# A change to a kernel

A Trainium2 kernel in Tile. Each change is traced through the code before it is run; then its result is given, and at the end why.

## The inputs

From the reference program:

~~~python
D_MODEL = 1024
BATCH = 1
SEQ = 256
DEPTH = 2
D_MIX = 2 * D_MODEL
ATTN_HEAD_DIM = 128
N_ATTN_HEADS = D_MODEL // ATTN_HEAD_DIM
D_ATTN = N_ATTN_HEADS * ATTN_HEAD_DIM
MOBA_BLOCK = 256
MOBA_TOPK = 3
Q_BLOCK = 128
SSD_HEAD_DIM = 64
D_SSD = D_MIX - D_ATTN
N_SSD_HEADS = D_SSD // SSD_HEAD_DIM
SSD_GROUPS = 2
SSD_STATE = 128
SSD_CONV = 4
SSD_CHUNK = 256
D_CONV_CH = D_SSD + 2 * SSD_GROUPS * SSD_STATE
D_IN_PROJ = 4 * D_ATTN + D_SSD + D_CONV_CH + N_SSD_HEADS
SEQ_ALIGN = 256
EPS = 1e-6
kernel_name = "hymba_moba_ssd_hybrid"
_drawn_inputs = setup_inputs
def setup_inputs(seed: int = 0) -> dict:
    key = jax.random.key(seed)
    ks = jax.random.split(key, 13)
    f32 = jnp.float32
    x = jax.random.normal(ks[0], (BATCH, SEQ, D_MODEL), f32)
    ln_w = 1.0 + 0.01 * jax.random.normal(ks[1], (DEPTH, D_MODEL), f32)
    w_in = jax.random.normal(ks[2], (DEPTH, D_MODEL, D_IN_PROJ), f32) * D_MODEL ** -0.5
    q_norm_w = 1.0 + 0.01 * jax.random.normal(ks[3], (DEPTH, ATTN_HEAD_DIM), f32)
    k_norm_w = 1.0 + 0.01 * jax.random.normal(ks[4], (DEPTH, ATTN_HEAD_DIM), f32)
    conv_w = jax.random.normal(ks[5], (DEPTH, SSD_CONV, D_CONV_CH), f32) * SSD_CONV ** -0.5
    conv_b = 0.01 * jax.random.normal(ks[6], (DEPTH, D_CONV_CH), f32)
    dt0 = jnp.exp(jax.random.uniform(ks[7], (DEPTH, N_SSD_HEADS), f32,
                                     minval=float(np.log(1e-3)), maxval=float(np.log(1e-1))))
    dt_bias = dt0 + jnp.log(-jnp.expm1(-dt0))
    a_log = jnp.log(jax.random.uniform(ks[8], (DEPTH, N_SSD_HEADS), f32, minval=1.0, maxval=16.0))
    d_skip = 1.0 + 0.01 * jax.random.normal(ks[9], (DEPTH, N_SSD_HEADS), f32)
    ssd_norm_w = 1.0 + 0.01 * jax.random.normal(ks[10], (DEPTH, D_SSD), f32)
    w_out = jax.random.normal(ks[11], (DEPTH, D_MIX, D_MODEL), f32) * D_MIX ** -0.5
    return {"x": x, "ln_w": ln_w, "w_in": w_in, "q_norm_w": q_norm_w, "k_norm_w": k_norm_w,
            "conv_w": conv_w, "conv_b": conv_b, "dt_bias": dt_bias, "a_log": a_log,
            "d_skip": d_skip, "ssd_norm_w": ssd_norm_w, "w_out": w_out}
def setup_inputs(seed=0):
    import zlib
    import numpy as np
    out = dict(_drawn_inputs(seed))
    spreads = {}
    factors = {'ln_w': 4.343,
     'q_norm_w': 8.0,
     'k_norm_w': 8.0,
     'conv_b': 4.821,
     'd_skip': 8.0,
     'ssd_norm_w': 6.874}
    for name, (base, spread) in spreads.items():
        noise = np.random.default_rng([zlib.crc32(name.encode()), seed]).standard_normal(out[name].shape)
        drawn = base * np.exp(spread * noise) if base else spread * noise
        out[name] = __import__('jax').numpy.asarray(drawn.astype(out[name].dtype))
    for name, factor in factors.items():
        out[name] = (out[name] * factor).astype(out[name].dtype)
    return out
~~~

## The kernel

This version passes the check below.

~~~python
from contextlib import ExitStack
import numpy as np
import concourse.bass as bass
import concourse.tile as tile
from concourse import mybir
from concourse._compat import with_exitstack
F32 = mybir.dt.float32
F32R = mybir.dt.float32r
AF = mybir.ActivationFunctionType
ALU = mybir.AluOpType
AX = mybir.AxisListType
P = 128
S = 256
D = 1024
KT = D // P
NL = 2
NH = 8
NS = 16
NG = 2
EPS = 1e-6
NEG = -1.0e36
C_QN, C_KN, C_CW, C_CB, C_SW, C_DS, C_LN, C_DTB, C_AL = 0, 1, 2, 50, 62, 70, 78, 86, 102
NPAR = 118
V_W = (348, 348, 344)
CHUNKS = [(n, 0, 8, 512) for n in ("q0", "k0")]
CHUNKS += [("v%d" % i, 0, 8, V_W[i]) for i in range(3)]
CHUNKS += [(n, 0, 8, 512) for n in ("q1", "k1", "x2", "x0", "x1", "g0", "g1", "z0", "z1")]
CHUNKS += [("oa%d" % i, 0, 8, 512) for i in range(2)]
CHUNKS += [("ob%d" % i, 8, 2, 512) for i in range(2)]
CHUNKS += [("oc%d" % i, 10, 6, 512) for i in range(2)]
KR = 2
KS = 2
NB = 8
def w_size():
    return NL * sum(P * k * w for _, _, k, w in CHUNKS)
class Weights:
    def __init__(self, nc, raw_pool, wh_pool, wl_pool, w):
        self.nc, self.w = nc, w
        self.raw_pool, self.wh_pool, self.wl_pool = raw_pool, wh_pool, wl_pool
        self.loads, self.subs, self.index = [], [], {}
        off = 0
        for l in range(NL):
            for name, _, kt, wd in CHUNKS:
                self.index[(l, name)] = len(self.subs)
                for r in range(kt // KR):
                    for s in range(KR // KS):
                        self.subs.append((len(self.loads), s, wd))
                    self.loads.append((off, wd))
                    off += P * KR * wd
        self.nload = 0
        self.raw = {}
        self.parts = {}
        self.done = [False] * len(self.subs)
        self.freed = 0
        self.prepped = 0
    def load(self, upto):
        while self.nload <= min(upto, len(self.loads) - 1):
            off, wd = self.loads[self.nload]
            n = KR * wd
            t = self.raw_pool.tile([P, KR, 512], F32, tag="raw", name=f"raw{self.nload}")
            src = self.w[off:off + P * n].rearrange("(p k n) -> p k n", p=P, k=KR)
            self.nc.sync.dma_start(t[:, :, :wd], src)
            self.raw[self.nload] = t
            self.nload += 1
    def pump(self, upto=None):
        nc = self.nc
        upto = len(self.subs) if upto is None else upto
        while self.prepped < upto and self.prepped - self.freed < NB:
            i = self.prepped
            li, s, wd = self.subs[i]
            self.load(li + (RAWB - 1 if s == 0 else RAWB - 1))
            src = self.raw[li][:, s * KS:(s + 1) * KS, :wd]
            h = self.wh_pool.tile([P, KS, 512], F32R, tag="wh", name=f"wh{i}")
            lo = self.wl_pool.tile([P, KS, 512], F32R, tag="wl", name=f"wl{i}")
            nc.scalar.copy(h[:, :, :wd], src)
            sub = nc.gpsimd if i in ON_POOL else nc.vector
            sub.tensor_tensor(lo[:, :, :wd], src, h[:, :, :wd].bitcast(F32), ALU.subtract)
            self.parts[i] = (h, lo)
            if s == KR // KS - 1:
                del self.raw[li]
            self.prepped += 1
    def free(self, i):
        self.done[i] = True
        while self.freed < len(self.subs) and self.done[self.freed]:
            self.parts.pop(self.freed, None)
            self.freed += 1
RAWB = 4
WARM = 10
ON_POOL = (0, 4)
URGENT = 400
@with_exitstack
def hybrid_kernel(ctx: ExitStack, tc: tile.TileContext, x, par, w, out):
    nc = tc.nc
    act, dve, pool, pe = nc.scalar, nc.vector, nc.gpsimd, nc.tensor
    const = ctx.enter_context(tc.tile_pool(name="const", bufs=1))
    keep = ctx.enter_context(tc.tile_pool(name="keep", bufs=1))
    tmp = ctx.enter_context(tc.tile_pool(name="tmp", bufs=2))
    small = ctx.enter_context(tc.tile_pool(name="small", bufs=4))
    raw_pool = ctx.enter_context(tc.tile_pool(name="raw_pool", bufs=RAWB))
    wh_pool = ctx.enter_context(tc.tile_pool(name="wh_pool", bufs=NB))
    wl_pool = ctx.enter_context(tc.tile_pool(name="wl_pool", bufs=NB))
    dram = ctx.enter_context(tc.tile_pool(name="dram", bufs=2, space=bass.MemoryType.DRAM))
    ps_p = ctx.enter_context(tc.tile_pool(name="ps_p", bufs=4, space=bass.MemoryType.PSUM))
    ps_s = ctx.enter_context(tc.tile_pool(name="ps_s", bufs=4, space=bass.MemoryType.PSUM))
    def bank(name):
        return ps_s.tile([P, 512], F32, tag="ps_s", name=name)
    ws = Weights(nc, raw_pool, wh_pool, wl_pool, w)
    x_sb = [keep.tile([P, D], F32, tag=f"x{t}", name=f"x{t}") for t in range(2)]
    nc.sync.dma_start(x_sb[0][:, :512], x[0:P, :512])
    nc.sync.dma_start(x_sb[0][:, 512:], x[0:P, 512:])
    par_sb = const.tile([P, NL * NPAR], F32, name="par_sb")
    ws.load(0)
    nc.sync.dma_start(par_sb, par)
    ws.load(1)
    nc.sync.dma_start(x_sb[1], x[P:2 * P, :])
    ones = const.tile([P, P], F32, name="ones")
    dve.memset(ones, 1.0)
    warm = ps_s.tile([P, 512], F32, tag="ps_s", name="warm")
    for i in range(WARM):
        pe.matmul(warm[:, 0:P], ones, ones, start=(i == 0), stop=(i == WARM - 1))
    io = tmp.tile([P, 512], F32, tag="th", name="io")
    pool.iota(io, pattern=[[1, 512]], base=-256, channel_multiplier=-1,
              allow_small_or_imprecise_dtypes=True)
    ident = const.tile([P, P], F32, name="ident")
    dve.tensor_scalar(ident, io[:, 256:384], 0.0, None, ALU.is_equal)
    tri = const.tile([P, 384], F32, name="tri")
    dve.tensor_scalar(tri, io[:, 128:512], 0.0, None, ALU.is_ge)
    base = const.tile([P, 384], F32, name="base")
    dve.tensor_scalar(base[:, 0:128], io[:, 256:384], 0.0, NEG, ALU.is_gt, ALU.mult)
    dve.tensor_scalar(base[:, 128:384], io[:, 128:384], 0.0, NEG, ALU.is_gt, ALU.mult)
    dve.tensor_tensor(base[:, 0:128], base[:, 0:128], io[:, 256:384], ALU.add)
    dve.tensor_tensor(base[:, 128:384], base[:, 128:384], io[:, 128:384], ALU.add)
    mhalf = const.tile([P, 8], F32, name="mhalf")
    dve.memset(mhalf, -0.5)
    def rpow(o, i):
        n = i.shape[-1]
        pool.tensor_tensor(o, i, mhalf[:, :n], ALU.pow)
    def split(h, l, src):
        act.copy(h, src)
        dve.tensor_tensor(l, src, h.bitcast(F32), ALU.subtract)
    tasks = []
    now = [0]
    def resume(g):
        d = next(g, None)
        if d is not None:
            tasks.append((now[0] + d, g))
    def tick():
        now[0] += 1
        due = [z for z in tasks if z[0] <= now[0]]
        tasks[:] = [z for z in tasks if z[0] > now[0]]
        for _, g in due:
            resume(g)
    def drain():
        while tasks:
            tick()
    def mm_tokens(L, name, t, lh, ll, ps, start, stop, last, cols=None):
        i0 = ws.index[(L, name)]
        k0, kt, wd = next((k, n, c) for nm, k, n, c in CHUNKS if nm == name)
        ts = slice(t * P, (t + 1) * P)
        cs = slice(*(cols or (0, wd)))
        for s in range(kt // KS):
            ws.pump()
            wh, wl = ws.parts[i0 + s]
            for kk in range(KS):
                kl = k0 % KT + s * KS + kk
                first = start and s == 0 and kk == 0
                final = stop and s * KS + kk == kt - 1
                pe.matmul(ps[:, cs], lh[:, kl, ts], wh[:, kk, cs], start=first, stop=False)
                pe.matmul(ps[:, cs], ll[:, kl, ts], wh[:, kk, cs], start=False, stop=False)
                pe.matmul(ps[:, cs], lh[:, kl, ts], wl[:, kk, cs], start=False, stop=final)
            if last:
                ws.free(i0 + s)
            tick()
    def mm_pair(L, name, pr, lh, ll, ps, last):
        i0 = ws.index[(L, name)]
        for s in range(KT // KS):
            ws.pump()
            wh, wl = ws.parts[i0 + s]
            for kk in range(KS):
                k = s * KS + kk
                for c in range(2):
                    o = ps[:, c * S:(c + 1) * S]
                    cs = slice((pr * 2 + c) * P, (pr * 2 + c + 1) * P)
                    pe.matmul(o, wh[:, kk, cs], lh[:, k, :], start=(k == 0 and c == 0), stop=False)
                    pe.matmul(o, wh[:, kk, cs], ll[:, k, :], start=False, stop=False)
                    pe.matmul(o, wl[:, kk, cs], lh[:, k, :], start=False,
                              stop=(k == KT - 1 and c == 1))
            if last:
                ws.free(i0 + s)
            tick()
    def urgent():
        return tc.high_priority(offset=URGENT)
    def pre_norm(L, t, hT, lT, ms, wait, first=False):
        xs = x_sb[t]
        with urgent():
            me = small.tile([P, 1], F32, tag="me", name="me")
            dve.scalar_tensor_tensor(me, ms[:, 0:1], EPS, ms[:, 1:2], ALU.add, ALU.add)
            rs = small.tile([P, 1], F32, tag="rs", name="rs")
            rpow(rs, me)
            hn = tmp.tile([P, D], F32, tag="sq", name="hn", bufs=1)
            for half in range(2):
                cs = slice(half * 512, (half + 1) * 512)
                if half == 0:
                    dve.tensor_scalar(hn[:, cs], xs[:, cs], rs, None, ALU.mult)
                else:
                    act.activation(hn[:, cs], xs[:, cs], AF.Copy, scale=rs)
        yield wait
        hw = []
        with urgent():
            for half in range(2):
                tp = bank("tp")
                for j in range(4):
                    k = half * 4 + j
                    pe.transpose(tp[:, j * P:(j + 1) * P], hn[:, k * P:(k + 1) * P], ident)
                c0 = L * NPAR + C_LN + half * 4
                hw.append(tmp.tile([P, 4, P], F32, tag="xd", name="hw"))
                dve.tensor_tensor(hw[half], tp.rearrange("p (j n) -> p j n", j=4),
                                  par_sb[:, c0:c0 + 4].unsqueeze(2).to_broadcast([P, 4, P]),
                                  ALU.mult)
        if first:
            yield 0
        with urgent():
            for half in range(2):
                o = (slice(None), slice(half * 4, half * 4 + 4), slice(t * P, (t + 1) * P))
                act.copy(hT[o], hw[half])
            for half in range(2):
                o = (slice(None), slice(half * 4, half * 4 + 4), slice(t * P, (t + 1) * P))
                dve.tensor_tensor(lT[o], hw[half], hT[o].bitcast(F32), ALU.subtract)
    def square_sum(t, j, ms):
        with urgent():
            junk = tmp.tile([P, 512], F32, tag="th", name="junk")
            act.activation(junk, x_sb[t][:, j * 512:(j + 1) * 512], AF.Square, scale=1.0 / 32.0,
                           accum_out=ms[:, j:j + 1])
    def qk_post(L, ps, c, t, dst, col, a, b):
        sq = tmp.tile([P, 512], F32, tag="th", name="qsq")
        ss = small.tile([P, 4], F32, tag="ss", name="ss")
        for j in range(4):
            js = slice(j * P, (j + 1) * P)
            act.activation(sq[:, js], ps[:, js], AF.Square, accum_out=ss[:, j:j + 1])
        se = small.tile([P, 4], F32, tag="se", name="se")
        dve.tensor_scalar(se, ss, a, b, ALU.mult, ALU.add)
        rr = small.tile([P, 4], F32, tag="rr", name="rr")
        rpow(rr, se)
        qn = tmp.tile([P, 512], F32, tag="cv", name="qn")
        dve.tensor_tensor(qn.rearrange("p (h d) -> p h d", h=4),
                          ps.rearrange("p (h d) -> p h d", h=4),
                          rr.unsqueeze(2).to_broadcast([P, 4, P]), ALU.mult)
        yield 4
        tp = bank("qtp")
        for j in range(4):
            pe.transpose(tp[:, j * P:(j + 1) * P], qn[:, j * P:(j + 1) * P], ident)
        act.activation(dst[:, 4 * c:4 * c + 4, t * P:(t + 1) * P],
                       tp.rearrange("p (h n) -> p h n", h=4), AF.Copy,
                       scale=par_sb[:, L * NPAR + col:L * NPAR + col + 1])
    def attn_head(h, qT, kT, v_sb, aT, wait):
        yield wait
        sp = bank("sp")
        pe.matmul(sp[:, 0:128], qT[:, h, 0:128], kT[:, h, 0:128], start=True, stop=True)
        pe.matmul(sp[:, 128:384], qT[:, h, 128:256], kT[:, h, :], start=True, stop=True)
        sc = tmp.tile([P, 384], F32, tag="sc", name="sc")
        dve.scalar_tensor_tensor(sc, base, 2.0 ** -(h + 1), sp[:, 0:384], ALU.mult, ALU.add)
        mx = small.tile([P, 2], F32, tag="mx", name="mx")
        dve.tensor_reduce(mx[:, 0:1], sc[:, 0:128], AX.X, ALU.max, negate=True)
        dve.tensor_reduce(mx[:, 1:2], sc[:, 128:384], AX.X, ALU.max, negate=True)
        sm = small.tile([P, 2], F32, tag="sm", name="sm")
        act.activation(sc[:, 0:128], sc[:, 0:128], AF.Exp, bias=mx[:, 0:1], accum_out=sm[:, 0:1])
        act.activation(sc[:, 128:384], sc[:, 128:384], AF.Exp, bias=mx[:, 1:2],
                       accum_out=sm[:, 1:2])
        ri = small.tile([P, 2], F32, tag="ri", name="ri")
        dve.reciprocal(ri, sm)
        dve.tensor_scalar(sc[:, 0:128], sc[:, 0:128], ri[:, 0:1], None, ALU.mult)
        dve.tensor_scalar(sc[:, 128:384], sc[:, 128:384], ri[:, 1:2], None, ALU.mult)
        yield 5
        pp = bank("pp")
        for j in range(3):
            pe.transpose(pp[:, j * P:(j + 1) * P], sc[:, j * P:(j + 1) * P], ident)
        pT = tmp.tile([P, 384], F32, tag="pT", name="pT")
        act.copy(pT, pp[:, 0:384])
        yield 2
        po = bank("po")
        hs = slice(h * P, (h + 1) * P)
        pe.matmul(po[:, 0:256], v_sb[:, 0, hs], pT[:, 0:256], start=True, stop=False)
        pe.matmul(po[:, 128:256], v_sb[:, 1, hs], pT[:, 256:384], start=False, stop=True)
        act.copy(aT[:, h, :], po[:, 0:256])
    def decay(L, dtr, dt, dth, ac, nac, cb):
        pc = L * NPAR
        def sm_tile(name):
            return small.tile([P, 2, NS], F32, tag=name, name=name, bufs=1)
        ab, e1, zd, z2, pl, da = (sm_tile(n) for n in ("ab", "e1", "zd", "z2", "pl", "da"))
        act.activation(ab, dtr, AF.Abs)
        act.activation(e1, ab, AF.Exp, scale=-1.0)
        dve.tensor_scalar(zd, e1, 2.0, None, ALU.add)
        dve.reciprocal(zd, zd)
        dve.tensor_tensor(zd, zd, e1, ALU.mult)
        dve.tensor_tensor(z2, zd, zd, ALU.mult)
        dve.tensor_scalar(pl, z2, 1.0 / 17.0, None, ALU.mult)
        for i in range(7, 0, -1):
            dve.scalar_tensor_tensor(pl, pl, 1.0 / (2 * i + 1), z2, ALU.add, ALU.mult)
        dve.scalar_tensor_tensor(pl, pl, 1.0, zd, ALU.add, ALU.mult)
        dve.tensor_scalar(pl, pl, 2.0, None, ALU.mult)
        dve.scalar_tensor_tensor(dt, dtr, 0.0, pl, ALU.max, ALU.add)
        ea = small.tile([P, NS], F32, tag="ea", name="ea", bufs=1)
        act.activation(ea, par_sb[:, pc + C_AL:pc + C_AL + NS], AF.Exp)
        dve.tensor_tensor(da, dt, ea.unsqueeze(1).to_broadcast([P, 2, NS]), ALU.mult)
        dve.tensor_scalar(dth, dt, 0.5, None, ALU.mult)
        yield 6
        cp = bank("cp")
        pe.matmul(cp[:NS, 0:256], da[:, 0, :], tri[:, 128:384], start=True, stop=False)
        pe.matmul(cp[:NS, 128:256], da[:, 1, :], tri[:, 128:256], start=False, stop=True)
        cT = small.tile([NS, S], F32, tag="cT", name="cT", bufs=1)
        dve.tensor_copy(cT, cp[:NS, 0:256])
        cd = dram.tile([NS * S], F32, tag="cd", name=f"cd{L}")
        nc.sync.dma_start(cd.rearrange("(h s) -> h s", h=NS), cT)
        for g in range(NG):
            src = cd[g * 8 * S:(g + 1) * 8 * S].unsqueeze(0).broadcast_to([P, 8 * S])
            nc.sync.dma_start(cb[g].rearrange("p h s -> p (h s)"), src)
        yield 1
        cq = bank("cq")
        for t in range(2):
            pe.transpose(cq[:, t * NS:(t + 1) * NS], cT[:, t * P:(t + 1) * P], ident[:NS, :NS])
        dve.tensor_copy(ac, cq[:, 0:NS])
        dve.tensor_scalar(nac, cq[:, NS:2 * NS], -1.0, None, ALU.mult)
    def conv(L, ps, pr, dst):
        pc = L * NPAR
        rw = tmp.tile([P, 2, S + 3], F32, tag="rw", name="rw")
        dve.memset(rw[:, :, 0:3], 0.0)
        act.copy(rw[:, :, 3:S + 3], ps.rearrange("p (c n) -> p c n", c=2))
        cv = tmp.tile([P, 2, S], F32, tag="cv", name="cv")
        for c in range(2):
            ct = 2 * pr + c
            def cw(k):
                o = pc + C_CW + k * 12 + ct
                return par_sb[:, o:o + 1]
            act.activation(cv[:, c, :], ps[:, c * S:(c + 1) * S], AF.Identity,
                           bias=par_sb[:, pc + C_CB + ct:pc + C_CB + ct + 1], scale=cw(3))
            for k in range(3):
                dve.scalar_tensor_tensor(cv[:, c, :], rw[:, c, k:k + S], cw(k), cv[:, c, :],
                                         ALU.mult, ALU.add)
        th = tmp.tile([P, 2, S], F32, tag="th", name="th")
        act.activation(th, cv, AF.Tanh, scale=0.5)
        dve.scalar_tensor_tensor(dst, th, 1.0, cv, ALU.add, ALU.mult)
    def cb_mask(bc, g, cm):
        yield 4
        bp = bank("bp")
        pe.matmul(bp[:, 0:256], bc[:, g, 0:128], bc[:, 2 + g, :], start=True, stop=True)
        pe.matmul(bp[:, 256:384], bc[:, g, 128:256], bc[:, 2 + g, 128:256], start=True, stop=True)
        dve.scalar_tensor_tensor(cm[:, 0:256], bp[:, 0:256], 0.25, tri[:, 128:384],
                                 ALU.mult, ALU.mult)
        dve.scalar_tensor_tensor(cm[:, 256:384], bp[:, 256:384], 0.25, tri[:, 128:256],
                                 ALU.mult, ALU.mult)
    def ssd_quarter(L, pr, x2, dth, ac, nac, cb, cm, dsh):
        g, q = pr // 2, pr % 2
        e_lo = cb[g][:, 4 * q:4 * q + 4, :]
        e_hi = keep.tile([P, 4, P], F32, tag="ehi", name=f"ehi{pr}_{L}", bufs=2)
        for j in range(4):
            h = 4 * pr + j
            act.activation(e_hi[:, j, :], e_lo[:, j, 128:256], AF.Relu, bias=nac[:, h:h + 1])
            dve.tensor_scalar(e_lo[:, j, :], e_lo[:, j, :], ac[:, h:h + 1], 0.0,
                              ALU.subtract, ALU.max)
        act.activation(e_hi, e_hi, AF.Exp, scale=-1.0)
        act.activation(e_lo, e_lo, AF.Exp, scale=-1.0)
        dve.tensor_tensor(e_hi, e_hi, cm[:, 256:384].unsqueeze(1).to_broadcast([P, 4, P]), ALU.mult)
        dve.tensor_tensor(e_lo, e_lo, cm[:, 0:256].unsqueeze(1).to_broadcast([P, 4, S]), ALU.mult)
        yield 4
        tp = bank("xtp")
        xd = tmp.tile([P, 2, 256], F32, tag="xd", name="xd")
        for t in range(2):
            for j in range(2):
                pe.transpose(tp[:, (2 * t + j) * P:(2 * t + j + 1) * P],
                             x2[:, 2 * pr + j, t * P:(t + 1) * P], ident)
        for t in range(2):
            dve.tensor_tensor(
                xd[:, t, :].rearrange("p (h d) -> p h d", h=4),
                tp[:, t * 256:(t + 1) * 256].rearrange("p (h d) -> p h d", h=4),
                dth[:, t, pr * 4:(pr + 1) * 4].unsqueeze(2).to_broadcast([P, 4, 64]), ALU.mult)
        yield 4
        yp = bank("yp")
        for i in range(2):
            for r in range(2):
                j = 2 * i + r
                h = 4 * pr + j
                xs = slice(j * 64, (j + 1) * 64)
                o = slice(r * 64, (r + 1) * 64)
                pe.matmul(yp[o, i * S:(i + 1) * S], xd[:, 0, xs], e_lo[:, j, :],
                          start=True, stop=False)
                pe.matmul(yp[o, i * S + 128:(i + 1) * S], xd[:, 1, xs], e_hi[:, j, :],
                          start=False, stop=True)
        for i in range(2):
            ct = 2 * pr + i
            dve.scalar_tensor_tensor(x2[:, ct, :], x2[:, ct, :], dsh[:, ct:ct + 1],
                                     yp[:, i * S:(i + 1) * S], ALU.mult, ALU.add)
    def silu2(ps):
        th = tmp.tile([P, 512], F32, tag="th", name="thz")
        act.activation(th, ps, AF.Tanh, scale=0.5)
        g2 = tmp.tile([P, 512], F32, tag="cv", name="g2z")
        dve.scalar_tensor_tensor(g2, th, 1.0, ps, ALU.add, ALU.mult)
        return g2.rearrange("p (c n) -> p c n", c=2)
    def group_norm(L, g, y, sh, sl):
        pc = L * NPAR
        gs = slice(4 * g, 4 * g + 4)
        sq = tmp.tile([P, 4, S], F32, tag="sq", name="ysq", bufs=1)
        act.activation(sq, y[:, gs, :], AF.Square)
        sr = tmp.tile([P, S], F32, tag="sr", name="sr", bufs=1)
        dve.tensor_reduce(sr, sq.rearrange("p c n -> p n c"), AX.X, ALU.add)
        yield 3
        np_ = bank("np")
        for t in range(2):
            pe.matmul(np_[:, t:t + 1], sr[:, t * P:(t + 1) * P], ones[:, 0:1],
                      start=True, stop=True)
        nv = small.tile([P, 2], F32, tag="nv", name="nv")
        dve.tensor_scalar(nv, np_[:, 0:2], 1.0 / 512.0, 4.0 * EPS, ALU.mult, ALU.add)
        rn = small.tile([P, 2], F32, tag="rn", name="rn")
        rpow(rn, nv)
        dg = tmp.tile([P, S], F32, tag="sr", name="dg", bufs=1)
        for t in range(2):
            ts = slice(t * P, (t + 1) * P)
            dve.tensor_scalar(dg[:, ts], ident, rn[:, t:t + 1], None, ALU.mult)
        yield 2
        rg = bank("rg")
        for t in range(2):
            ts = slice(t * P, (t + 1) * P)
            pe.matmul(rg[:, ts], ones, dg[:, ts], start=True, stop=True)
        for c in range(4):
            ct = 4 * g + c
            dve.scalar_tensor_tensor(y[:, ct, :], y[:, ct, :],
                                     par_sb[:, pc + C_SW + ct:pc + C_SW + ct + 1], rg[:, 0:256],
                                     ALU.mult, ALU.mult)
            if c % 2:
                split(sh[:, ct - 1:ct + 1, :], sl[:, ct - 1:ct + 1, :], y[:, ct - 1:ct + 1, :])
    hT = lT = None
    msum = [None, None]
    for t in range(2):
        msum[t] = small.tile([P, 2], F32, tag="ms", name=f"ms{t}")
    for j in range(2):
        square_sum(0, j, msum[0])
    for L in range(NL):
        pc = L * NPAR
        if L == 0:
            hT = keep.tile([P, KT, S], F32R, tag="hT", name=f"hT{L}")
            lT = keep.tile([P, KT, S], F32R, tag="lT", name=f"lT{L}")
            with tc.manual_schedule(engines={mybir.EngineType.Activation, mybir.EngineType.DVE,
                                             mybir.EngineType.PE}):
                start = pre_norm(L, 0, hT, lT, msum[0], 0, True)
                next(start)
                next(start)
                ws.pump(1)
                next(start, None)
                ws.pump(2)
            ws.pump(4)
            for j in range(2):
                square_sum(1, j, msum[1])
        resume(pre_norm(L, 1, hT, lT, msum[1], 7))
        qT = keep.tile([P, NH, S], F32, tag="qT", name=f"qT{L}")
        kT = keep.tile([P, NH, S], F32, tag="kT", name=f"kT{L}")
        v_sb = keep.tile([P, 2, D], F32, tag="v", name=f"v{L}")
        aT = keep.tile([P, NH, S], F32, tag="aT", name=f"aT{L}")
        cb = [keep.tile([P, 8, S], F32, tag=f"cb{g}", name=f"cb{g}_{L}") for g in range(NG)]
        def sm_tile(name):
            return small.tile([P, 2, NS], F32, tag=name, name=name, bufs=1)
        dtr, dt, dth = (sm_tile(n) for n in ("dtr", "dt", "dth"))
        ac, nac = (small.tile([P, NS], F32, tag=n, name=n, bufs=1) for n in ("ac", "nac"))
        def qk(nm, c, t):
            ps = ps_p.tile([P, 512], F32, tag="ps_p", name=f"{nm}{c}{t}")
            mm_tokens(L, f"{nm}{c}", t, hT, lT, ps, True, True, t == 1)
            if nm == "q":
                resume(qk_post(L, ps, c, t, qT, C_QN, 1.0, P * EPS))
            else:
                resume(qk_post(L, ps, c, t, kT, C_KN, 1.0 / P, EPS))
        for t in range(2):
            qk("q", 0, t)
            qk("k", 0, t)
        for c in range(3):
            for t in range(2):
                ps = ps_p.tile([P, 512], F32, tag="ps_p", name=f"v{c}{t}")
                mm_tokens(L, f"v{c}", t, hT, lT, ps, True, True, t == 1)
                c0 = 348 * c
                n = min(348, D - c0)
                act.copy(v_sb[:, t, c0:c0 + n], ps[:, :n])
                if c == 2:
                    dve.tensor_tensor(dtr[:, t, :], ps[:, n:n + NS],
                                      par_sb[:, pc + C_DTB:pc + C_DTB + NS], ALU.add)
        resume(decay(L, dtr, dt, dth, ac, nac, cb))
        for h in range(4):
            resume(attn_head(h, qT, kT, v_sb, aT, 1 + 4 * h))
        for nm in ("q", "k"):
            for t in range(2):
                qk(nm, 1, t)
        for h in range(4, 8):
            resume(attn_head(h, qT, kT, v_sb, aT, 6 + 4 * (h - 4)))
        x2 = keep.tile([P, 8, S], F32, tag="x2", name=f"x2_{L}")
        bc = keep.tile([P, 4, S], F32, tag="bc", name=f"bc{L}")
        cms = []
        for pr in (4, 5, 0, 1, 2, 3):
            ps = ps_p.tile([P, 512], F32, tag="ps_p", name=f"xb{pr}")
            mm_pair(L, f"x{pr // 2}", pr % 2, hT, lT, ps, pr % 2 == 1)
            if pr >= 4:
                conv(L, ps, pr, bc[:, 2 * pr - 8:2 * pr - 6, :])
                if pr == 5:
                    for g in range(NG):
                        cms.append(tmp.tile([P, 384], F32, tag="cm", name=f"cm{g}"))
                        resume(cb_mask(bc, g, cms[g]))
                    dsh = small.tile([P, 8], F32, tag="dsh", name="dsh", bufs=1)
                    dve.tensor_scalar(dsh, par_sb[:, pc + C_DS:pc + C_DS + 8], 0.5, None, ALU.mult)
            else:
                conv(L, ps, pr, x2[:, 2 * pr:2 * pr + 2, :])
                resume(ssd_quarter(L, pr, x2, dth, ac, nac, cb, cms[pr // 2], dsh))
        ah = keep.tile([P, 8, S], F32R, tag="qT", name=f"ah{L}")
        al = keep.tile([P, 8, S], F32R, tag="kT", name=f"al{L}")
        for pr in range(4):
            ps = ps_p.tile([P, 512], F32, tag="ps_p", name=f"g{pr}")
            mm_pair(L, f"g{pr // 2}", pr % 2, hT, lT, ps, pr % 2 == 1)
            hs = slice(2 * pr, 2 * pr + 2)
            dve.scalar_tensor_tensor(aT[:, hs, :], silu2(ps), 0.5, aT[:, hs, :],
                                     ALU.mult, ALU.mult)
            split(ah[:, hs, :], al[:, hs, :], aT[:, hs, :])
        sh = keep.tile([P, 8, S], F32R, tag="cb0", name=f"sh{L}")
        sl = keep.tile([P, 8, S], F32R, tag="cb1", name=f"sl{L}")
        for pr in range(4):
            ps = ps_p.tile([P, 512], F32, tag="ps_p", name=f"z{pr}")
            mm_pair(L, f"z{pr // 2}", pr % 2, hT, lT, ps, pr % 2 == 1)
            ys = x2[:, 2 * pr:2 * pr + 2, :]
            dve.tensor_tensor(ys, ys, silu2(ps), ALU.mult)
            if pr % 2 == 1:
                resume(group_norm(L, pr // 2, x2, sh, sl))
        po = {}
        for j in range(2):
            for t in range(2):
                po[t, j] = ps_p.tile([P, 512], F32, tag="ps_p", name=f"o{t}{j}")
                mm_tokens(L, f"oa{j}", t, ah, al, po[t, j], True, False, t == 1)
        drain()
        for j in range(2):
            for t in range(2):
                mm_tokens(L, f"ob{j}", t, sh, sl, po[t, j], False, False, t == 1)
        region = tc.manual_schedule(engines={mybir.EngineType.PE})
        for t in range(2):
            msum[t] = small.tile([P, 2], F32, tag="ms", name=f"ms{t}")
            if t == 1:
                region.__enter__()
            for j in range(2):
                mm_tokens(L, f"oc{j}", t, sh, sl, po[t, j], False, True, t == 1)
                for a, b in [(0, 256), (256, 512)] if L == NL - 1 and t == j == 1 else [(0, 512)]:
                    cs = slice(j * 512 + a, j * 512 + b)
                    xs = x_sb[t][:, cs]
                    with urgent():
                        dve.tensor_tensor(xs, xs, po[t, j][:, a:b], ALU.add)
                    if L == NL - 1:
                        nc.sync.dma_start(out[t * P:(t + 1) * P, cs], xs)
                if L < NL - 1:
                    square_sum(t, j, msum[t])
            if t == 0 and L < NL - 1:
                hT = keep.tile([P, KT, S], F32R, tag="hT", name=f"hT{L + 1}")
                lT = keep.tile([P, KT, S], F32R, tag="lT", name=f"lT{L + 1}")
                resume(pre_norm(L + 1, 0, hT, lT, msum[0], 2))
        drain()
        region.__exit__(None, None, None)
def layout(inputs):
    f = {n: np.asarray(a) for n, a in inputs.items()}
    cuts = {"q": 0, "k": 1024, "v": 2048, "g": 3072, "z": 4096, "x": 5120}
    ws, ps = [], []
    for l in range(NL):
        wi, wo = f["w_in"][l], f["w_out"][l]
        vd = np.concatenate([wi[:, 2048:3072], wi[:, 6656:6672]], axis=1)
        for name, k0, kt, wd in CHUNKS:
            i = int(name[-1])
            if name[0] == "o":
                src = wo[k0 * P:(k0 + kt) * P, i * 512:(i + 1) * 512]
            elif name[0] == "v":
                src = vd[:, i * 348:i * 348 + wd]
            else:
                c0 = cuts[name[0]] + i * 512
                src = wi[:, c0:c0 + wd]
            ws.append(src.reshape(kt // KR, KR, P, wd).transpose(0, 2, 1, 3).reshape(-1))
        cols = [f["q_norm_w"][l][:, None], f["k_norm_w"][l][:, None]]
        cols += [f["conv_w"][l][k].reshape(12, P).T for k in range(4)]
        cols += [f["conv_b"][l].reshape(12, P).T, f["ssd_norm_w"][l].reshape(8, P).T,
                 np.repeat(f["d_skip"][l], 64).reshape(8, P).T, f["ln_w"][l].reshape(8, P).T,
                 np.broadcast_to(f["dt_bias"][l], (P, NS)), np.broadcast_to(f["a_log"][l], (P, NS))]
        ps.append(np.concatenate(cols, axis=1))
    return {"x": f["x"].reshape(S, D), "par": np.concatenate(ps, axis=1),
            "w": np.concatenate(ws)}
_INS = ["x", "par", "w"]
_OUTS = [((S, D), "float32")]
def kernel(**inputs):
    import numpy as _np
    import concourse.bacc as _bacc
    import concourse.tile as _tile
    from concourse import mybir as _mybir
    from concourse.bass_utils import run_bass_kernel_spmd as _run
    nc = _bacc.Bacc("TRN2", target_bir_lowering=False, num_devices=1)
    arrays, args = {}, []
    laid = layout(inputs)
    for name in _INS:
        a = _np.ascontiguousarray(laid[name])
        arrays[f"in_{name}_dram"] = a
        args.append(nc.dram_tensor(f"in_{name}_dram", a.shape, _mybir.dt.from_np(a.dtype), kind="ExternalInput").ap())
    for i, (shape, dtype) in enumerate(_OUTS):
        dt = _mybir.dt.from_np(_np.dtype(dtype))
        args.append(nc.dram_tensor(f"out_{i}_dram", shape, dt, kind="ExternalOutput").ap())
    with _tile.TileContext(nc, schedule_with_timeline_sim=True) as tc:
        hybrid_kernel(tc, *args)
    r = _run(nc, [arrays], core_ids=[0])
    got = tuple(r.results[0][f"out_{i}_dram"] for i in range(len(_OUTS)))
    return got[0].reshape(1, S, D)
~~~

## The check

Each version is built for the chip and then run in the instruction-level simulator with its race detector on. The run must end, and the outputs must be finite and agree with the reference within bounds. A version can fail by a data race, a semaphore race, a deadlock, NaN or inf, wrong values, a read of memory that it has not written, or a refusal by the build. The simulator fills memory that was never written with NaN and refuses most reads of bytes that still belong to an earlier tile. Tile gives a tile its slot at its first write; tiles of one tag take their slots in the order in which the code first writes them, while other ready work may be reordered; a deadlock over slots is found when the kernel is built.

## Change 1, to the kernel above

~~~diff
--- before.py
+++ after.py
@@ -22,15 +22,15 @@
 C_QN, C_KN, C_CW, C_CB, C_SW, C_DS, C_LN, C_DTB, C_AL = 0, 1, 2, 50, 62, 70, 78, 86, 102
 NPAR = 118
 V_W = (348, 348, 344)
-CHUNKS = [(n, 0, 8, 512) for n in ("q0", "k0")]
-CHUNKS += [("v%d" % i, 0, 8, V_W[i]) for i in range(3)]
-CHUNKS += [(n, 0, 8, 512) for n in ("q1", "k1", "x2", "x0", "x1", "g0", "g1", "z0", "z1")]
+CHUNKS = [("v%d" % i, 0, 8, V_W[i]) for i in range(3)]
+CHUNKS += [(n, 0, 8, 512) for n in ("q0", "k0", "q1", "k1", "x2", "x0", "x1", "g0", "g1", "z0", "z1")]
 CHUNKS += [("oa%d" % i, 0, 8, 512) for i in range(2)]
 CHUNKS += [("ob%d" % i, 8, 2, 512) for i in range(2)]
 CHUNKS += [("oc%d" % i, 10, 6, 512) for i in range(2)]
 KR = 2
 KS = 2
 NB = 8
+NX = P * KT * S
 def w_size():
     return NL * sum(P * k * w for _, _, k, w in CHUNKS)
 class Weights:
@@ -38,7 +38,7 @@
         self.nc, self.w = nc, w
         self.raw_pool, self.wh_pool, self.wl_pool = raw_pool, wh_pool, wl_pool
         self.loads, self.subs, self.index = [], [], {}
-        off = 0
+        off = NX
         for l in range(NL):
             for name, _, kt, wd in CHUNKS:
                 self.index[(l, name)] = len(self.subs)
@@ -106,13 +106,16 @@
         return ps_s.tile([P, 512], F32, tag="ps_s", name=name)
     ws = Weights(nc, raw_pool, wh_pool, wl_pool, w)
     x_sb = [keep.tile([P, D], F32, tag=f"x{t}", name=f"x{t}") for t in range(2)]
-    nc.sync.dma_start(x_sb[0][:, :512], x[0:P, :512])
-    nc.sync.dma_start(x_sb[0][:, 512:], x[0:P, 512:])
     par_sb = const.tile([P, NL * NPAR], F32, name="par_sb")
-    ws.load(0)
-    nc.sync.dma_start(par_sb, par)
-    ws.load(1)
-    nc.sync.dma_start(x_sb[1], x[P:2 * P, :])
+    nc.scalar.dma_start(par_sb, par)
+    xT = keep.tile([P, KT, S], F32, tag="aT", name="xT")
+    xsrc = w[0:NX].rearrange("(p k n) -> p k n", p=P, k=KT)
+    for s in range(KT // KS):
+        ks = slice(s * KS, (s + 1) * KS)
+        nc.sync.dma_start(xT[:, ks, :], xsrc[:, ks, :])
+        ws.load(s)
+    for t in range(2):
+        nc.sync.dma_start(x_sb[t], x[t * P:(t + 1) * P, :])
     ones = const.tile([P, P], F32, name="ones")
     dve.memset(ones, 1.0)
     warm = ps_s.tile([P, 512], F32, tag="ps_s", name="warm")
@@ -153,21 +156,21 @@
     def drain():
         while tasks:
             tick()
-    def mm_tokens(L, name, t, lh, ll, ps, start, stop, last, cols=None):
+    def mm_tokens(L, name, ts, lh, ll, pss, start, stop, last):
         i0 = ws.index[(L, name)]
         k0, kt, wd = next((k, n, c) for nm, k, n, c in CHUNKS if nm == name)
-        ts = slice(t * P, (t + 1) * P)
-        cs = slice(*(cols or (0, wd)))
         for s in range(kt // KS):
             ws.pump()
             wh, wl = ws.parts[i0 + s]
-            for kk in range(KS):
-                kl = k0 % KT + s * KS + kk
-                first = start and s == 0 and kk == 0
-                final = stop and s * KS + kk == kt - 1
-                pe.matmul(ps[:, cs], lh[:, kl, ts], wh[:, kk, cs], start=first, stop=False)
-                pe.matmul(ps[:, cs], ll[:, kl, ts], wh[:, kk, cs], start=False, stop=False)
-                pe.matmul(ps[:, cs], lh[:, kl, ts], wl[:, kk, cs], start=False, stop=final)
+            for t, ps in zip(ts, pss):
+                tl = slice(t * P, (t + 1) * P)
+                for kk in range(KS):
+                    kl = k0 % KT + s * KS + kk
+                    first = start and s == 0 and kk == 0
+                    final = stop and s * KS + kk == kt - 1
+                    pe.matmul(ps[:, :wd], lh[:, kl, tl], wh[:, kk, :wd], start=first, stop=False)
+                    pe.matmul(ps[:, :wd], ll[:, kl, tl], wh[:, kk, :wd], start=False, stop=False)
+                    pe.matmul(ps[:, :wd], lh[:, kl, tl], wl[:, kk, :wd], start=False, stop=final)
             if last:
                 ws.free(i0 + s)
             tick()
@@ -190,7 +193,7 @@
             tick()
     def urgent():
         return tc.high_priority(offset=URGENT)
-    def pre_norm(L, t, hT, lT, ms, wait, first=False):
+    def pre_norm(L, t, hT, lT, ms, wait):
         xs = x_sb[t]
         with urgent():
             me = small.tile([P, 1], F32, tag="me", name="me")
@@ -217,8 +220,6 @@
                 dve.tensor_tensor(hw[half], tp.rearrange("p (j n) -> p j n", j=4),
                                   par_sb[:, c0:c0 + 4].unsqueeze(2).to_broadcast([P, 4, P]),
                                   ALU.mult)
-        if first:
-            yield 0
         with urgent():
             for half in range(2):
                 o = (slice(None), slice(half * 4, half * 4 + 4), slice(t * P, (t + 1) * P))
@@ -226,6 +227,37 @@
             for half in range(2):
                 o = (slice(None), slice(half * 4, half * 4 + 4), slice(t * P, (t + 1) * P))
                 dve.tensor_tensor(lT[o], hw[half], hT[o].bitcast(F32), ALU.subtract)
+    def first_tokens(s, hr, lr):
+        ks = slice(s * KS, (s + 1) * KS)
+        for k in range(s * KS, (s + 1) * KS):
+            act.activation(hr[:, k, :], xT[:, k, :], AF.Copy, scale=par_sb[:, C_LN + k:C_LN + k + 1])
+        dve.tensor_tensor(xT[:, ks, :], xT[:, ks, :],
+                          par_sb[:, C_LN + s * KS:C_LN + (s + 1) * KS].unsqueeze(2)
+                          .to_broadcast([P, KS, S]), ALU.mult)
+        dve.tensor_tensor(lr[:, ks, :], xT[:, ks, :], hr[:, ks, :].bitcast(F32), ALU.subtract)
+    def first_scale(rs):
+        for t in range(2):
+            ms = small.tile([P, 2], F32, tag="ms", name=f"ms{t}")
+            for j in range(2):
+                square_sum(t, j, ms)
+            me = small.tile([P, 1], F32, tag="me", name="me")
+            dve.scalar_tensor_tensor(me, ms[:, 0:1], EPS, ms[:, 1:2], ALU.add, ALU.add)
+            rpow(rs[:, t:t + 1], me)
+    def first_norm(rs, hT, lT):
+        dg = tmp.tile([P, S], F32, tag="sr", name="dg0", bufs=1)
+        for t in range(2):
+            tl = slice(t * P, (t + 1) * P)
+            dve.tensor_scalar(dg[:, tl], ident, rs[:, t:t + 1], None, ALU.mult)
+        yield 2
+        rg = bank("rg0")
+        for t in range(2):
+            tl = slice(t * P, (t + 1) * P)
+            pe.matmul(rg[:, tl], ones, dg[:, tl], start=True, stop=True)
+        for half in range(2):
+            ks = slice(half * 4, half * 4 + 4)
+            dve.tensor_tensor(xT[:, ks, :], xT[:, ks, :],
+                              rg[:, 0:S].unsqueeze(1).to_broadcast([P, 4, S]), ALU.mult)
+            split(hT[:, ks, :], lT[:, ks, :], xT[:, ks, :])
     def square_sum(t, j, ms):
         with urgent():
             junk = tmp.tile([P, 512], F32, tag="th", name="junk")
@@ -429,62 +461,68 @@
                 split(sh[:, ct - 1:ct + 1, :], sl[:, ct - 1:ct + 1, :], y[:, ct - 1:ct + 1, :])
     hT = lT = None
     msum = [None, None]
-    for t in range(2):
-        msum[t] = small.tile([P, 2], F32, tag="ms", name=f"ms{t}")
-    for j in range(2):
-        square_sum(0, j, msum[0])
     for L in range(NL):
         pc = L * NPAR
         if L == 0:
             hT = keep.tile([P, KT, S], F32R, tag="hT", name=f"hT{L}")
             lT = keep.tile([P, KT, S], F32R, tag="lT", name=f"lT{L}")
-            with tc.manual_schedule(engines={mybir.EngineType.Activation, mybir.EngineType.DVE,
-                                             mybir.EngineType.PE}):
-                start = pre_norm(L, 0, hT, lT, msum[0], 0, True)
-                next(start)
-                next(start)
-                ws.pump(1)
-                next(start, None)
-                ws.pump(2)
-            ws.pump(4)
-            for j in range(2):
-                square_sum(1, j, msum[1])
-        resume(pre_norm(L, 1, hT, lT, msum[1], 7))
-        qT = keep.tile([P, NH, S], F32, tag="qT", name=f"qT{L}")
-        kT = keep.tile([P, NH, S], F32, tag="kT", name=f"kT{L}")
+            hv = keep.tile([P, KT, S], F32R, tag="qT", name="hr")
+            lv = keep.tile([P, KT, S], F32R, tag="kT", name="lr")
+            with tc.manual_schedule(engines={mybir.EngineType.Activation, mybir.EngineType.DVE}):
+                for s in range(KT // KS):
+                    first_tokens(s, hv, lv)
+                    ws.pump(s + 1)
+            rs0 = small.tile([P, 2], F32, tag="rs0", name="rs0", bufs=1)
+            first_scale(rs0)
+        else:
+            hv, lv = hT, lT
+            resume(pre_norm(L, 1, hT, lT, msum[1], 7))
         v_sb = keep.tile([P, 2, D], F32, tag="v", name=f"v{L}")
-        aT = keep.tile([P, NH, S], F32, tag="aT", name=f"aT{L}")
         cb = [keep.tile([P, 8, S], F32, tag=f"cb{g}", name=f"cb{g}_{L}") for g in range(NG)]
         def sm_tile(name):
             return small.tile([P, 2, NS], F32, tag=name, name=name, bufs=1)
         dtr, dt, dth = (sm_tile(n) for n in ("dtr", "dt", "dth"))
         ac, nac = (small.tile([P, NS], F32, tag=n, name=n, bufs=1) for n in ("ac", "nac"))
-        def qk(nm, c, t):
-            ps = ps_p.tile([P, 512], F32, tag="ps_p", name=f"{nm}{c}{t}")
-            mm_tokens(L, f"{nm}{c}", t, hT, lT, ps, True, True, t == 1)
-            if nm == "q":
-                resume(qk_post(L, ps, c, t, qT, C_QN, 1.0, P * EPS))
+        def qk(nm, c):
+            pss = [ps_p.tile([P, 512], F32, tag="ps_p", name=f"{nm}{c}{t}") for t in range(2)]
+            mm_tokens(L, f"{nm}{c}", (0, 1), hT, lT, pss, True, True, True)
+            for t in range(2):
+                if nm == "q":
+                    resume(qk_post(L, pss[t], c, t, qT, C_QN, 1.0, P * EPS))
+                else:
+                    resume(qk_post(L, pss[t], c, t, kT, C_KN, 1.0 / P, EPS))
+        def v_post(c, t, ps):
+            c0 = 348 * c
+            n = min(348, D - c0)
+            b = par_sb[:, pc + C_DTB:pc + C_DTB + NS]
+            if L == 0:
+                act.activation(v_sb[:, t, c0:c0 + n], ps[:, :n], AF.Copy, scale=rs0[:, t:t + 1])
             else:
-                resume(qk_post(L, ps, c, t, kT, C_KN, 1.0 / P, EPS))
-        for t in range(2):
-            qk("q", 0, t)
-            qk("k", 0, t)
-        for c in range(3):
-            for t in range(2):
-                ps = ps_p.tile([P, 512], F32, tag="ps_p", name=f"v{c}{t}")
-                mm_tokens(L, f"v{c}", t, hT, lT, ps, True, True, t == 1)
-                c0 = 348 * c
-                n = min(348, D - c0)
                 act.copy(v_sb[:, t, c0:c0 + n], ps[:, :n])
-                if c == 2:
-                    dve.tensor_tensor(dtr[:, t, :], ps[:, n:n + NS],
-                                      par_sb[:, pc + C_DTB:pc + C_DTB + NS], ALU.add)
+            if c == 2 and L == 0:
+                dve.scalar_tensor_tensor(dtr[:, t, :], ps[:, n:n + NS], rs0[:, t:t + 1], b,
+                                         ALU.mult, ALU.add)
+            elif c == 2:
+                dve.tensor_tensor(dtr[:, t, :], ps[:, n:n + NS], b, ALU.add)
+        for cs, ts in (((0,), (0, 1)), ((1,), (0, 1)), ((2,), (0, 1))) if L == 0 else (
+                ((0, 1), (0,)), ((0, 1), (1,)), ((2,), (0, 1))):
+            for c in cs:
+                pss = [ps_p.tile([P, 512], F32, tag="ps_p", name=f"v{c}{t}") for t in ts]
+                mm_tokens(L, f"v{c}", ts, hv, lv, pss, True, True, ts[-1] == 1)
+                if L == 0 and c == 0:
+                    resume(first_norm(rs0, hT, lT))
+                for t, ps in zip(ts, pss):
+                    v_post(c, t, ps)
         resume(decay(L, dtr, dt, dth, ac, nac, cb))
+        qT = keep.tile([P, NH, S], F32, tag="qT", name=f"qT{L}")
+        kT = keep.tile([P, NH, S], F32, tag="kT", name=f"kT{L}")
+        qk("q", 0)
+        qk("k", 0)
+        aT = keep.tile([P, NH, S], F32, tag="aT", name=f"aT{L}")
         for h in range(4):
-            resume(attn_head(h, qT, kT, v_sb, aT, 1 + 4 * h))
-        for nm in ("q", "k"):
-            for t in range(2):
-                qk(nm, 1, t)
+            resume(attn_head(h, qT, kT, v_sb, aT, 5 + 4 * h))
+        qk("q", 1)
+        qk("k", 1)
         for h in range(4, 8):
             resume(attn_head(h, qT, kT, v_sb, aT, 6 + 4 * (h - 4)))
         x2 = keep.tile([P, 8, S], F32, tag="x2", name=f"x2_{L}")
@@ -526,18 +564,18 @@
         for j in range(2):
             for t in range(2):
                 po[t, j] = ps_p.tile([P, 512], F32, tag="ps_p", name=f"o{t}{j}")
-                mm_tokens(L, f"oa{j}", t, ah, al, po[t, j], True, False, t == 1)
+                mm_tokens(L, f"oa{j}", (t,), ah, al, (po[t, j],), True, False, t == 1)
         drain()
         for j in range(2):
             for t in range(2):
-                mm_tokens(L, f"ob{j}", t, sh, sl, po[t, j], False, False, t == 1)
+                mm_tokens(L, f"ob{j}", (t,), sh, sl, (po[t, j],), False, False, t == 1)
         region = tc.manual_schedule(engines={mybir.EngineType.PE})
         for t in range(2):
             msum[t] = small.tile([P, 2], F32, tag="ms", name=f"ms{t}")
             if t == 1:
                 region.__enter__()
             for j in range(2):
-                mm_tokens(L, f"oc{j}", t, sh, sl, po[t, j], False, True, t == 1)
+                mm_tokens(L, f"oc{j}", (t,), sh, sl, (po[t, j],), False, True, t == 1)
                 for a, b in [(0, 256), (256, 512)] if L == NL - 1 and t == j == 1 else [(0, 512)]:
                     cs = slice(j * 512 + a, j * 512 + b)
                     xs = x_sb[t][:, cs]
@@ -556,7 +594,7 @@
 def layout(inputs):
     f = {n: np.asarray(a) for n, a in inputs.items()}
     cuts = {"q": 0, "k": 1024, "v": 2048, "g": 3072, "z": 4096, "x": 5120}
-    ws, ps = [], []
+    ws, ps = [f["x"].reshape(S, KT, P).transpose(2, 1, 0).reshape(-1)], []
     for l in range(NL):
         wi, wo = f["w_in"][l], f["w_out"][l]
         vd = np.concatenate([wi[:, 2048:3072], wi[:, 6656:6672]], axis=1)
~~~

### Trace

1. The diff, hunk by hunk.
 - `CHUNKS`: `v0..v2` now come first, then `q0,k0,q1,...`. `NX = P*KT*S` is 262144 elements.
 - `off = NX`: weight loads start after a transposed copy of x at the front of `w`.
 - Start-up: `par` moves to the scalar queue. `xT` [128,8,256] takes tag `aT`, filled by four sync DMAs interleaved with `ws.load(s)`; `x_sb` is loaded last.
 - `mm_tokens` takes tuples of token tiles and PSUM banks.
 - `pre_norm` loses `first`. New: `first_tokens`, `first_scale`, `first_norm` (tags `ms`, `me`, `rs0`, `sr`, a `ps_s` bank).
 - Layer start: `hr`, `lr` take tags `qT`, `kT`; the v projection runs first; `qk` handles both token tiles; head waits become `5 + 4 * h`.
 - `oa/ob/oc` calls pass one-element tuples; `layout` prepends x.

2. Does the DRAM layout match? `x.reshape(S, KT, P).transpose(2, 1, 0)` flattens as (p,k,s), and the kernel reads `"(p k n) -> p k n"` over `w[0:NX]`. So xT[p,k,s] = x[s,128k+p]. `ln_w.reshape(8, P).T` puts ln_w[128k+p] in column `C_LN + k`, the scale used for L=0. Weights start at 262144 both in `off` and in the concatenation, and both follow `CHUNKS`. The layout agrees.

3. Weight order and the eight slots. L=0 consumes v0 (subs 0–3), v1 (4–7), v2 (8–11), then q0, k0, q1, k1, each freed at once because `last` holds. In L=1, `((0, 1), (0,))` uses v0 and v1 without freeing: 4+4=8 subs, exactly `prepped - freed < NB`, with the layer-0 oc parts already freed at t=1. Then `((0, 1), (1,))` frees v0 and v1 one by one, and v2 is pumped as they go. Every `ws.parts[i0 + s]` exists when looked up.
 Raw slots: `ws.load(0..3)` fills four. `pump(1)` asks for load 3, already done; `pump(2)` asks for load 4, which reuses raw0 after its copy and pool subtraction, both already emitted.

4. The manual region. Per s, ACT does two activations reading xT and writing `hr`; DVE then overwrites `xT[:, ks]` and writes `lr`; then `pump(s + 1)`. Can DVE overwrite xT before ACT has read it? The accesses share a tile, so a tracked write-after-read edge orders them. Apart from DVE's wait for its own write of `xT[:, ks]`, ACT waits only on DMAs here and DVE only on ACT and DMAs; the `par` DMA is issued ahead of the region on the scalar queue. No cycle arises.

5. Layer-0 arithmetic. v uses x·ln without rs, and PSUM has tokens on partitions, so `scale=rs0[:, t:t+1]` is the right per-token factor. `dtr` is ps·rs0 + bias; n=328, columns 328–343 of 344. `first_scale` sums x²/1024 in two halves, adds EPS, and raises to -0.5 on pool in SBUF. Both columns of `rs0` are written before `v_post` and `first_norm` in code order. `first_norm` makes diag(rs), multiplies by ones, so `rg[p,n] = rs[n]`, which scales xT's token axis. The two `start=True` writes to that bank use disjoint columns and accumulate nothing, so the bit clearing described in the Trainium skill's PSUM page does no harm. DVE takes one PSUM input here and in the `dtr` instruction, which is legal.

6. Is hT written before it is read? `resume(first_norm)` follows v0 and yields 2, so its second part is emitted at the second tick of v1. q0 comes after v2. The v matmuls read `hr` and `lr`, separate tiles. In L=1, `pre_norm(1, 1)` waits 7 ticks, landing in v1 t=0's third step (4+3); the first t=1 read is v0 t=1, after tick 8. Both orders hold.

7. Reused keep tags. xT's last access is in `first_norm`, while aT is first written by heads much later. `hr`, `lr` are last read by v2's matmuls; qT is first written in `qk_post`, emitted after that. The sizes are equal, 8 KiB per partition. Tag order agrees with data order.

8. `mm_tokens` with two banks: `start=first` is evaluated per ps, each in its own `ps_p` bank, so neither clears the other's bits. A pair uses two of four banks; the v and `qk` evacuations are emitted right after.

9. Tag `cv`, two slots. q0's posts make two `qn`, both yielding 4. k0's fourth tick emits both transposes before k0's posts make two more. q1 and k1 repeat this; k1's are emitted on the fourth tick of pr=4, before `conv` writes `cv`. It fits exactly.

10. Tag `sc`, two slots. Let T be the end of k0. Heads 0–3 start at T+5, 9, 13, 17. q1 and k1 now take only 8 ticks, so heads 4–7 start at T+14, 18, 22, 26. `sc` lives five ticks: h2 13–18, h4 14–19, h3 17–22. Three are live at 17, in two slots: does that deadlock? sc(h3) waits for h2's transposes, emitted at 18. These need a bank for `pp`. Ahead in tag order stand sp(h3) and sp(h5), both held by blocked `sc` writes; pp(h2) takes a third of four. Earlier, sp(h4) waits on h1, whose pp is emitted at 14 with banks free. h2's transposes depend on nothing of h3, so h2 releases, h3 proceeds; h4's pp at 19 releases h5. At 22, h6 waits for h3, whose pp follows in the same tick. `cb_mask` at 20 drains without `sc`. `pT`, two slots, is held only two ticks per head. The chain stalls but always ends.

11. Readers after attention. Head 0 at T+5 follows k0's posts at T+4; head 4 at T+14 follows k1's at T+12. Head 7 ends at T+33; the last conv is at T+32, and the first aT gating write comes after g0's ticks at T+36. `ah` and `al` overwrite qT and kT after head 7's reads. `decay` finishes 7 ticks after v2, before the first `ssd_quarter`.

12. Weighing. No unwritten read, bank clash or arithmetic slip was found. The riskiest new access is sc(h3) at three live tiles, closed by pp(h2) obtaining a bank behind only sp(h3) and sp(h5). The forecast is a pass, with residual risk in slot scheduling.

Verdict before the run: it passes the check (chance of passing: 85 in 100).

### Result

The version passed the check. It also gave the right result on a Trainium2 chip.

## Why change 1 passed

A near version read memory that it had not written, or went out of bounds:

~~~text
RuntimeError: Attempt to read data for sbuf tensor hT1_2568 (id: 418) accessed memory that's potentially conflicting with
  - hT0_129 (line 467, id: 20)
~~~

From that version to this one:

~~~diff
--- before.py
+++ after.py
@@ -492,22 +492,26 @@
                 else:
                     resume(qk_post(L, pss[t], c, t, kT, C_KN, 1.0 / P, EPS))
-        for c in range(3):
-            pss = [ps_p.tile([P, 512], F32, tag="ps_p", name=f"v{c}{t}") for t in range(2)]
-            mm_tokens(L, f"v{c}", (0, 1), hv, lv, pss, True, True, True)
-            if L == 0 and c == 0:
-                resume(first_norm(rs0, hT, lT))
+        def v_post(c, t, ps):
             c0 = 348 * c
             n = min(348, D - c0)
-            for t, ps in enumerate(pss):
-                b = par_sb[:, pc + C_DTB:pc + C_DTB + NS]
-                if L == 0:
-                    act.activation(v_sb[:, t, c0:c0 + n], ps[:, :n], AF.Copy, scale=rs0[:, t:t + 1])
-                else:
-                    act.copy(v_sb[:, t, c0:c0 + n], ps[:, :n])
-                if c == 2 and L == 0:
-                    dve.scalar_tensor_tensor(dtr[:, t, :], ps[:, n:n + NS], rs0[:, t:t + 1], b,
-                                             ALU.mult, ALU.add)
-                elif c == 2:
-                    dve.tensor_tensor(dtr[:, t, :], ps[:, n:n + NS], b, ALU.add)
+            b = par_sb[:, pc + C_DTB:pc + C_DTB + NS]
+            if L == 0:
+                act.activation(v_sb[:, t, c0:c0 + n], ps[:, :n], AF.Copy, scale=rs0[:, t:t + 1])
+            else:
+                act.copy(v_sb[:, t, c0:c0 + n], ps[:, :n])
+            if c == 2 and L == 0:
+                dve.scalar_tensor_tensor(dtr[:, t, :], ps[:, n:n + NS], rs0[:, t:t + 1], b,
+                                         ALU.mult, ALU.add)
+            elif c == 2:
+                dve.tensor_tensor(dtr[:, t, :], ps[:, n:n + NS], b, ALU.add)
+        for cs, ts in (((0,), (0, 1)), ((1,), (0, 1)), ((2,), (0, 1))) if L == 0 else (
+                ((0, 1), (0,)), ((0, 1), (1,)), ((2,), (0, 1))):
+            for c in cs:
+                pss = [ps_p.tile([P, 512], F32, tag="ps_p", name=f"v{c}{t}") for t in ts]
+                mm_tokens(L, f"v{c}", ts, hv, lv, pss, True, True, ts[-1] == 1)
+                if L == 0 and c == 0:
+                    resume(first_norm(rs0, hT, lT))
+                for t, ps in zip(ts, pss):
+                    v_post(c, t, ps)
         resume(decay(L, dtr, dt, dth, ac, nac, cb))
         qT = keep.tile([P, NH, S], F32, tag="qT", name=f"qT{L}")
~~~

The place most easily broken is layer 1's first read of token tile 1. For L=1, `hv, lv = hT, lT`, and `resume(pre_norm(L, 1, hT, lT, msum[1], 7))` emits the writes of columns 128–255 of hT1 and lT1 only at the seventh tick.

The passing code walks `((0, 1), (0,)), ((0, 1), (1,))`. v0 and v1 on token tile 0 take 4 + 4 = 8 ticks. The write falls at v1's third tick, and the first read of tile 1 comes after the eighth. The original kernel ran q0 and k0 on tile 0 first, also 8 ticks.

The near version called `mm_tokens(L, f"v{c}", (0, 1), hv, lv, pss, True, True, True)` in both layers. In layer 1 its first step reads hT1's second half with no tick elapsed. The tag `hT` has one slot, so those bytes were hT0's, and the message names exactly hT1 against hT0. The matmul as reader is likely; the message prints no instruction. Layer 0 is safe because `hr` and `lr` are filled for all 256 tokens beforehand.

The split keeps v0 and v1 unfreed together: 4 + 4 sub-chunks, exactly `NB = 8`. The rule comes from the stated check and the message.

The trace in hindsight. The forecast was right. Step 6 decided it: "landing in v1 t=0's third step (4+3)" recounts correctly, with the tile 1 read after tick 8. Step 3's eight unfreed sub-chunks also recount.

Step 12 ranks "sc(h3) at three live tiles" as the riskiest access, whereas the near run broke at the hT1 order that step 6 had already closed. Step 10's schedule recounts: heads at 5, 9, 13, 17 and 14, 18, 22, 26.

The build settles its doubt over slots, and the pass settles the layer-0 scaling of step 5 within the check's bounds. No step rests on left-out lines.

To carry over. When a loop is merged so that one weight chunk serves both token tiles, count the ticks before the first read of the second tile against the delay of the generator that writes it, in each layer separately.
